# Transformer layer with two SwiGLU feed-forwards around sparse and sliding-window attention

A Trainium2 kernel in Tile, and a series of changes to it. Each change is traced through the code, then its result is given.

The kernel keeps most activations in SBUF and forms fp32-grade products from three fp32r matmuls on high and low halves. `Weights` streams weight blocks: a DMA into one of four "raw" tiles, a ScalarE copy for the high part, a subtract for the low part, and a ring of four slots in `W.hi` and `W.lo`. Blocks planned as early are split during the first feed-forward, stored to DRAM by the generator `W.early`, and copied back by `W.fetch`. In the attention part a Python `Schedule` fixes the emission order of projections, attention units and the gate fillers of `gate_early`, whose `z` outputs borrow "raw" tiles on their way to `zd`. The merge, the second feed-forward and the final norm follow in code order, with semaphores derived from the tile accesses.

## The inputs

The reference program's inputs, by name, type and shape:

~~~text
x: float32 [1, 512, 1024]
positions: int32 [1, 512]
norm_ffn1: float32 [1, 1024]
ffn1_gate: float32 [1, 1024, 2816]
ffn1_up: float32 [1, 1024, 2816]
ffn1_down: float32 [1, 2816, 1024]
norm_mix: float32 [1, 1024]
w_in: float32 [1, 1024, 3992]
cmp_pe_k: float32 [1, 32, 64]
cmp_k_w1: float32 [1, 2048, 256]
cmp_k_w2: float32 [1, 256, 64]
cmp_pe_v: float32 [1, 32, 64]
cmp_v_w1: float32 [1, 2048, 256]
cmp_v_w2: float32 [1, 256, 64]
swa_sinks: float32 [1, 8]
w_branch_a: float32 [1, 512, 1024]
w_branch_b: float32 [1, 512, 1024]
w_out: float32 [1, 1024, 1024]
norm_ffn2: float32 [1, 1024]
ffn2_gate: float32 [1, 1024, 2816]
ffn2_up: float32 [1, 1024, 2816]
ffn2_down: float32 [1, 2816, 1024]
norm_final: float32 [1024]
~~~

## The kernel

This version passes the check below. Parts that the changes do not touch are left out, as marked.

~~~python
import math
from contextlib import ExitStack
import concourse.bass as bass
import concourse.tile as tile
from concourse import mybir
from concourse._compat import with_exitstack
F32 = mybir.dt.float32
F32R = mybir.dt.float32r
I32 = mybir.dt.int32
AF = mybir.ActivationFunctionType
OP = mybir.AluOpType
AX = mybir.AxisListType
S = 512
D = 1024
KD = D // 128
DFF = 2816
NF = DFF // 128
EPS = 1e-6
THIRDS = ((0, 8), (8, 16), (16, 22))
WIN = 3992
C_Q, C_KC, C_SLC, C_WIN, C_GATE, C_SQ, C_SK, C_GA, C_GB = 0, 512, 768, 1024, 1280, 1304, 1816, 1944, 2968
BIG = 1e30
GB_EARLY = KD
NEVER = 1e9
LAST_ROWS = 0, 1, 4, 5, 2, 3
LAST_ORDER = 0, 1, 4, 5, 2, 3
TOP = 3e38
PI = 3.1415925
HALF_PI = math.pi / 2
TWO_PI = 2 * math.pi
MAGIC = 1.5 * 2.0 ** 23
# ... lines 32 to 39 left out
WRAP = math.remainder(65536.0, TWO_PI)
TWO_PI_PARTS = parts(TWO_PI)
WRAP_PARTS = parts(WRAP)
def f32(ap):
    return ap.bitcast(F32)
class Weights:
    SLOTS = 4
    AHEAD = 2
    RAW = 4
    def __init__(self, tc, ctx):
        self.nc = tc.nc
        self.raw_pool = ctx.enter_context(tc.tile_pool(name="wraw", bufs=self.RAW))
        pool = ctx.enter_context(tc.tile_pool(name="wring", bufs=1))
        self.hi = pool.tile([128, self.SLOTS, 8, 128], F32R, name="whi")
        self.lo = pool.tile([128, self.SLOTS, 8, 128], F32R, name="wlo")
        self.tc = tc
        self.blocks = []
        self.stored = {}
        self.raw = []
        self.apart = {}
        self.prepped = 0
        self.pos = 0
    def plan(self, ap, nk, early=False):
        if early:
            i = len(self.blocks)
            self.stored[i] = self.tc.dram_tile([2, 128, nk, 128], F32, name="early%d" % i)
        self.blocks.append((ap, nk))
    def early(self, pool):
        raw, out = {}, {}
        order = sorted(self.stored)
        for n in range(len(order) + 2):
            if n >= 2:
                i = order[n - 2]
                for part in range(2):
                    self.nc.sync.dma_start(self.stored[i][part], f32(out.pop((i, part))))
            if n < len(order):
                i = order[n]
                ap, nk = self.blocks[i]
                raw[i] = pool.tile([128, nk, 128], F32, name="eraw")
                self.nc.sync.dma_start(raw[i], ap)
            if 1 <= n <= len(order):
                i = order[n - 1]
                nk = self.blocks[i][1]
                hi, lo = (pool.tile([128, nk, 128], F32R, name=x) for x in ("ehi", "elo"))
                src = raw.pop(i)
                self.nc.scalar.copy(hi, src)
                self.nc.vector.tensor_tensor(lo, src, f32(hi), op=OP.subtract)
                out[i, 0], out[i, 1] = hi, lo
            yield
    def fetch(self, i):
        for part, w in enumerate(self.place(i)):
            self.nc.sync.dma_start(f32(w[:, :self.blocks[i][1]]), self.stored[i][part])
    def load(self, n):
        while len(self.raw) <= n and len(self.raw) < len(self.blocks):
            if len(self.raw) in self.stored:
                self.raw.append(None)
                continue
            ap, nk = self.blocks[len(self.raw)]
            t = self.raw_pool.tile([128, 8, 128], F32, name="raw")
            self.nc.sync.dma_start(t[:, :nk], ap)
            self.raw.append(t)
    def place(self, i):
        s = i % self.SLOTS
        return self.apart[i] if i in self.apart else (self.hi[:, s], self.lo[:, s])
    def high(self, i, k0, k1):
        self.nc.scalar.copy(self.place(i)[0][:, k0:k1], self.raw[i][:, k0:k1])
    def low(self, i, k0, k1, engine):
        hi, lo = (w[:, k0:k1] for w in self.place(i))
        engine.tensor_tensor(lo, self.raw[i][:, k0:k1], f32(hi), op=OP.subtract)
    def split(self, i, k0, k1):
        self.high(i, k0, k1)
        self.low(i, k0, k1, self.nc.vector)
    def prep(self, n):
        while self.prepped <= n and self.prepped < len(self.blocks):
            i = self.prepped
            self.load(i + self.RAW - 1)
            self.split(i, 0, self.blocks[i][1])
            self.prepped += 1
    def prep_pair(self):
        i = self.prepped
        if i > self.pos + 3:
            return
        self.load(i + self.RAW - 1)
        for k in range(0, self.blocks[i][1], 4):
            for b in range(2):
                self.split(i + b, k, k + 4)
        self.prepped += 2
        self.load(i + self.RAW + 1)
    def next(self):
        i = self.pos
        self.prep(i + self.AHEAD)
        self.pos += 1
        return self.place(i)
    def next_pair(self):
        i = self.pos
        assert i % 2 == 0
        self.prep(i + 1 + self.AHEAD)
        self.pos += 2
        s = i % self.SLOTS
        return self.hi[:, s:s + 2], self.lo[:, s:s + 2]
def flat(t):
    return t.rearrange("p a b -> p (a b)")
def dram(ap, offset, pattern):
    return bass.AP(tensor=ap.tensor, offset=ap.offset + offset, ap=pattern)
def cols(w, width, r0, nk, c0, n):
    return dram(w, r0 * width + c0, [[width, 128], [128 * width, nk], [1, n]])
class Ring:
    def __init__(self, n):
        self.at, self.count, self.where = [0.0] * n, 0, {}
    def ready(self):
        return self.at[self.count % len(self.at)]
    def take(self, key):
        self.where[key] = i = self.count % len(self.at)
        self.count += 1
        self.at[i] = NEVER
    def give(self, key, at):
        self.at[self.where.pop(key)] = at
class Task:
    def __init__(self, us, emit, take, give, rank):
        self.us, self.emit, self.take, self.give, self.rank = us, emit, take, give, rank
        self.left, self.next, self.ready = 0, [], 0.0
class Schedule:
    SEM = 0.15
    def __init__(self, **clocks):
        self.clock = {"pe": 0.0, "act": 0.0, "dve": 0.0, "pool": 0.0, **clocks}
        self.tasks = []
    def add(self, us, emit, after=(), take=(), give=(), rank=0):
        t = Task(us, emit, take, give, rank)
        t.seq = len(self.tasks)
        for p in after:
            if p is not None:
                t.left += 1
                p.next.append(t)
        self.tasks.append(t)
        return t
    def run(self):
        ready = [t for t in self.tasks if t.left == 0]
        for _ in self.tasks:
            best = None
            for t in ready:
                at = t.ready
                for ring, _ in t.take:
                    at = max(at, ring.ready())
                least = min(t.us.values())
                for e, us in t.us.items():
                    start = max(at, self.clock[e])
                    key = (start + us - least, t.rank, t.seq)
                    if best is None or key < best[0]:
                        best = key, t, e, start + us
            _, t, e, end = best
            assert end < NEVER
            for ring, key in t.take:
                ring.take(key)
            for ring, key in t.give:
                ring.give(key, end)
            self.clock[e] = end
            t.emit(e) if len(t.us) > 1 else t.emit()
            ready.remove(t)
            for n in t.next:
                n.left -= 1
                n.ready = max(n.ready, end + (0.0 if e in n.us and len(n.us) == 1 else self.SEM))
                if n.left == 0:
                    ready.append(n)
@with_exitstack
def layer(ctx, tc, a, out):
    nc = tc.nc
    tensor, scalar, vector, gpsimd = nc.tensor, nc.scalar, nc.vector, nc.gpsimd
    const = ctx.enter_context(tc.tile_pool(name="const", bufs=1))
    main = ctx.enter_context(tc.tile_pool(name="main", bufs=1))
    psum = ctx.enter_context(tc.tile_pool(name="psum", bufs=2, space=bass.MemoryType.PSUM))
    W = Weights(tc, ctx)
    ctx.enter_context(tc.manual_schedule())
    turn = [0]
    def acc(filler=True):
        turn[0] += 1
        return psum.tile([128, 512], F32, name="acc" if filler else ("acc", "o", "s")[turn[0] % 3])
    def tbank(dtype=F32):
        return psum.tile([128, 4, 128], dtype, name="tp")
    def pool(name, bufs=1, side="left"):
        return tc.tile_pool(name=name, bufs=bufs, side=side, reuse_waits="tile")
    def mm(out, lhsT, rhs, start, stop):
        tensor.matmul(out, lhsT, rhs, start=start, stop=stop)
    def split(hi, lo, src):
        scalar.copy(hi, src)
        vector.tensor_tensor(lo, src, f32(hi), op=OP.subtract)
    def plan_ffn(n, begun=0, rows=()):
        for f0, f1 in THIRDS:
# ... lines 227 to 233 left out
            for d in range(KD):
                W.plan(cols(a[f"ffn{n}_down"], D, f0 * 128, f1 - f0, d * 128, 128), f1 - f0)
    def plan_in(c0, n, early=False):
        for c in range(c0, c0 + n, 128):
            W.plan(cols(a["w_in"], WIN, 0, KD, c, 128), KD, early)
    def plan_compress(n, r, early=False):
        for c in range(2):
            W.plan(cols(a[n], 256, r * 1024, 8, c * 128, 128), 8, early)
# ... lines 242 to 265 left out
    uh = main.tile([128, KD, S], F32R, name="uh")
    ul = main.tile([128, KD, S], F32R, name="ul")
    G = main.tile([128, 16, S], F32R, name="G")
    sqacc = main.tile([128, S], F32, name="sqacc")
    r_b = main.tile([128, S], F32, name="r_b")
    ident = const.tile([128, 128], F32, name="ident")
    ident_r = const.tile([128, 128], F32R, name="ident_r")
    ones = const.tile([128, 128], F32, name="ones")
    mhalf = const.tile([128, 4], F32, name="mhalf")
# ... lines 275 to 278 left out
    cols_c = const.tile([128, 68], F32, name="cols_c")
# ... lines 280 to 282 left out
    cos = const.tile([128, 5, 64], F32, name="cos")
    sin = const.tile([128, 5, 64], F32, name="sin")
    w2 = const.tile([128, 2, 2, 64], F32, name="w2")
    sink = const.tile([128, 2, 8], F32, name="sink")
    mask_n = const.tile([128, 512], F32, name="mask_n")
    mask_s = const.tile([128, 256], F32, name="mask_s")
    mask_c = const.tile([128, 4, 32], F32, name="mask_c")
    seen = const.tile([128, 1], F32, name="seen")
    fold = const.tile([128, 192], F32, name="fold")
# ... lines 292 to 307 left out
    def rope_tables(p):
        inv = p.tile([128, 32], F32, name="inv")
        nc.scalar.dma_start(inv, dram(a["inv_freq"], 0, [[0, 128], [1, 32]]))
        pc = p.tile([128, 1], I32, name="pc")
# ... lines 312 to 314 left out
        p5 = p.tile([128, 5], F32, name="p5")
        vector.tensor_copy(p5[:, :4], pos)
        vector.tensor_copy(p5[:, 4:5], pc)
        def t(name):
            return p.tile([128, 5, 32], F32, name=name)
# ... lines 320 to 322 left out
        def times_rounded(dst, src, by):
            vector.tensor_scalar(dst, src, by, MAGIC, op0=OP.mult, op1=OP.add)
            vector.tensor_scalar(dst, dst, MAGIC, None, op0=OP.subtract)
        def less(dst, f, part, src):
            vector.scalar_tensor_tensor(dst, f, -part, src, op0=OP.mult, op1=OP.add)
# ... lines 328 to 353 left out
    def norm_in(d, norm):
        g = gains[:, norm, d:d + 1]
        scalar.activation(uh[:, d], h[:, d], AF.Identity, scale=g)
        vector.scalar_tensor_tensor(ul[:, d], h[:, d], g, f32(uh[:, d]), op0=OP.mult, op1=OP.subtract)
        square(d)
    def square(d):
        if d == 0:
            gpsimd.tensor_tensor(sqacc, h[:, d], h[:, d], op=OP.mult)
        else:
            sq = temp.tile([128, S], F32, name="turn_a")
            gpsimd.tensor_tensor(sq, h[:, d], h[:, d], op=OP.mult)
            gpsimd.tensor_tensor(sqacc, sqacc, sq, op=OP.add)
    def norm_col():
        ps = tbank()
        for t in range(4):
            mm(ps[:, 0, t:t + 1], sqacc[:, t * 128:(t + 1) * 128], ones[:, :1], True, True)
        return col_of(ps[:, 0, :4])
    def col_of(sums):
        v = temp.tile([128, 4], F32, name="nv", bufs=1)
        vector.tensor_scalar(v, sums, 1.0 / D, EPS, op0=OP.mult, op1=OP.add)
        y = temp.tile([128, 4], F32, name="ny", bufs=1)
        gpsimd.tensor_tensor(y, v, mhalf, op=OP.pow)
        b = temp.tile([128, 4], F32, name="nb", bufs=1)
        vector.tensor_tensor(b, y, y, op=OP.mult)
        vector.tensor_tensor(b, b, v, op=OP.mult)
        vector.tensor_scalar(b, b, -0.5, 1.5, op0=OP.mult, op1=OP.add)
        col = temp.tile([128, 4], F32, name="rcol", bufs=1)
# ... lines 381 to 390 left out
    def mm3(ps, w, x, n, amid=None):
        (wh, wl), (xh, xl) = w, x
        for k in range(n):
            if amid is not None and k == n * 3 // 4:
                amid()
            mm(ps, wh[:, k], xh(k), k == 0, False)
            mm(ps, wh[:, k], xl(k), False, False)
            mm(ps, wl[:, k], xh(k), False, k == n - 1)
    u_in = (lambda k: uh[:, k]), (lambda k: ul[:, k])
    g_in = (lambda k: G[:, k]), (lambda k: G[:, 8 + k])
    def swiglu(pg, pu, j):
        z = temp.tile([128, S], F32, name="z")
        vector.tensor_tensor(z, pg, r_b, op=OP.mult)
        s = temp.tile([128, S], F32, name="s")
        scalar.activation(s, z, AF.Silu)
        t = temp.tile([128, S], F32, name="t")
        vector.tensor_tensor(t, pu, r_b, op=OP.mult)
        g = temp.tile([128, S], F32, name="g")
        vector.tensor_tensor(g, s, t, op=OP.mult)
        split(G[:, j], G[:, 8 + j], g)
    def ffn(after, begun=(), side=None, finish=None, sums=None, early=None):
        norm = {}
        def col():
            norm["col"] = norm_col() if sums is None else col_of(sums)
        def rows():
            norm_rows(norm["col"])
            for j, b in enumerate(begun):
                swiglu(*b, j)
        for third, (f0, f1) in enumerate(THIRDS):
            for f in range(f0 + (len(begun) if f0 == 0 else 0), f1):
                first = f == len(begun)
                pg = acc(False)
                mm3(pg, W.next(), u_in, KD, col if first else None)
                pu = acc(False)
                mm3(pu, W.next(), u_in, KD, rows if first else None)
                if third == 2 and finish is not None:
                    next(finish)
                swiglu(pg, pu, f - f0)
                if side is not None:
                    next(side, None)
                if early is not None:
                    next(early, None)
            if third == 2 and finish is not None:
                for _ in finish:
                    pass
                return
            for d in range(KD):
                po = acc(False)
                mm3(po, W.next(), g_in, f1 - f0)
                vector.scalar_tensor_tensor(h[:, d], po, 0.5, h[:, d], op0=OP.mult, op1=OP.add)
                if early is not None and d % 2:
                    next(early, None)
                if third == 2:
                    after(d)
    hd = tc.dram_tile([KD, 128, S], F32, name="hd")
    with pool("h1") as h_pool, pool("temp1", 2) as temp, pool("tables") as tables, ExitStack() as starting:
        start = starting.enter_context(pool("start"))
        h = h_pool.tile([128, KD, S], F32, name="h")
        x = start.tile([128, 4, D], F32, name="x")
        rows = tables.tile([128, 128], F32, name="rows")
        posi = tables.tile([128, 128], I32, name="posi")
        w_in0 = start.tile([128, KD, 2, 256], F32, name="w_in0")
        nc.scalar.dma_start(rows[0:8], dram(a["norm_ffn1"], 0, [[128, 8], [1, 128]]))
        for d0, d1 in ((0, 1), (1, 2), (2, 4), (4, 6), (6, 8)):
# ... lines 455 to 467 left out
        def rows_in(n):
            ps = tbank()
            tensor.transpose(ps[:, 0, :n], rows[:n], ident[:n, :n])
            vector.tensor_copy(cols_c[:, :n], ps[:, 0, :n])
# ... lines 472 to 491 left out
        sums0 = tables.tile([128, 4], F32, name="sums0")
        x_sq = start.tile([128, D], F32, name="x_sq")
        def sum_squares(t):
            scalar.activation(x_sq, x[:, t], AF.Square, accum_out=sums0[:, t:t + 1])
        PAIRS = [(f, m) for f in range(2) for m in range(2)]
        def begin(pairs, k):
            for n in range(3):
                for f, m in pairs:
                    s = 2 * f + m
                    w = (W.hi, W.hi, W.lo)[n][:, s, k]
                    mm(begun[f][m], w, (uh, ul, uh)[n][:, k], k == 0 and n == 0, k == KD - 1 and n == 2)
        x_in(0)
        x_in(1)
        vector.tensor_copy(ident_r, ident)
        for d in range(KD - 2):
            begin(PAIRS, d)
            x_in(d + 2)
            if d >= 2:
                sum_squares(d - 2)
        W.load(2)
        load_rest()
        for pairs, d in ((PAIRS[:2], 6), (PAIRS[:2], 7), (PAIRS[2:], 6), (PAIRS[2:], 7)):
# ... lines 514 to 528 left out
        def to_mix(d):
            norm_in(d, 1)
            nc.sync.dma_start(hd[d], h[:, d])
        starting.close()
        with pool("stage", 2) as stage:
            ffn(to_mix, begun, side_work(), sums=sums0, early=W.early(stage))
    with ExitStack() as mixing:
        temp = mixing.enter_context(pool("temp2", 2))
        qk = mixing.enter_context(pool("qk"))
        ks_t = qk.tile([128, 2, S], F32R, name="ks_t")
        vs = qk.tile([128, 4, 128], F32R, name="vs")
        kc_t = qk.tile([128, 2, 64], F32R, name="kc_t")
        vc = qk.tile([64, 2, 128], F32R, name="vc")
        gate = qk.tile([128, 4, 24], F32, name="gate")
        nrow = qk.tile([128, 4], F32, name="nrow")
        att_stack = mixing.enter_context(ExitStack())
        kvp = att_stack.enter_context(pool("kv"))
        k_t = kvp.tile([128, 2, 2, 2, S], F32R, name="k_t")
        v = kvp.tile([128, 2, 4, 2, 128], F32R, name="v")
        att = att_stack.enter_context(pool("att", side="right"))
        pbuf = att.tile([128, 3, 4 * S], F32, name="pbuf")
        pts = att.tile([128, 2, 2, S], F32R, name="pts")
# ... lines 551 to 555 left out
        SQ, NQ = 0, 8
        blk = [G[:, i:i + 4].rearrange("p n (j c) -> p (n j) c", c=128) for i in (8, 12)]
        def heads(ps, n=64):
            return ps.rearrange("p t (a d) -> p t a d", d=n)
# ... lines 560 to 568 left out
        kcv_ps = [psum.tile([128, 512], F32, name=n)[:, None, :256] for n in "ooss"]
# ... lines 570 to 577 left out
            if k == 6:
                norm_rows(col)
                vector.tensor_scalar(nrow, col, -1.0, None, op0=OP.mult)
                rb = col[:, :, None].to_broadcast([128, 4, 64])
                for table in (cos, sin):
                    vector.tensor_tensor(table[:, :4], table[:, :4], rb, op=OP.mult)
        W.prep_pair()
        for t in range(4):
            kcv_done(t, kcv_ps[t])
        plan = Schedule(act=3.0, dve=5.0)
        r_acc, r_o, r_s, r_tp = (Ring(2) for _ in range(4))
        r_turn, r_ql, r_pt, r_up = Ring(2), Ring(1), Ring(2), Ring(1)
        r_p, r_pw, r_pc, r_z = Ring(3), Ring(2), Ring(2), Ring(3)
        PREP, FILL, FETCH = -2, 9000, 5.0
        engine = {"dve": vector, "pool": gpsimd}
        fill = [None]
        used, prepped, loaded = {}, {}, {}
        def task(engines, emit, after=(), **kw):
            if isinstance(engines, tuple):
                engines = {engines[0]: engines[1]}
            return plan.add(engines, emit, [x for x in after if x is not None], **kw)
        def either(us):
            return {"dve": us + 0.06, "pool": 2 * us + 0.1}
        last_low = [None]
        def prepare(first, n):
            for half in range(2):
                for i in range(first, first + n):
                    if i in W.stored:
                        if half == 0:
                            prepped[i, 0] = prepped[i, 1] = task(("sp", FETCH), lambda i=i: W.fetch(i),
                                                                 (used.get(i - W.SLOTS),), rank=PREP)
                        continue
                    if i < W.prepped:
                        prepped[i, half] = None
                        continue
                    nk = W.blocks[i][1] // 2
                    k = slice(half * nk, half * nk + nk)
                    us = nk * 128 / 960 + 0.07
                    if i - 1 in W.stored or i - 2 in W.stored:
                        loaded[i] = task(("sp", 2.0), lambda i=i: W.load(i), (used.get(i - W.SLOTS - 1),), rank=PREP)
                    t = task(("act", us), lambda i=i, k=k: W.high(i, k.start, k.stop),
                             (used.get(i - W.SLOTS), loaded.get(i)), rank=PREP)
                    def low(e, i=i, k=k, half=half):
                        W.low(i, k.start, k.stop, engine[e])
                        if half and i + 1 < pos[0]:
                            W.load(i + W.RAW)
                    x = prepped[i, half] = task(either(us), low, (t, last_low[0] if half else None), rank=PREP)
                    if half:
                        last_low[0] = x
        pos = [W.pos]
        def take_blocks(n):
            first = pos[0]
            pos[0] += n
            prepare(first, n)
            s = first % W.SLOTS
            if n == 2:
                return first, W.hi[:, s:s + 2], W.lo[:, s:s + 2]
            return first, W.hi[:, s], W.lo[:, s]
        def filler(us, emit, after, **kw):
            fill[0] = task(("pe", us), emit, (fill[0], *after), rank=FILL, **kw)
            return fill[0]
        class Bank:
            def get(self, name, dtype=F32, shape=(128, 512)):
                if not hasattr(self, "ps"):
                    self.ps = psum.tile(list(shape), dtype, name=name)
                return self.ps
        def project(done):
            first, hi, lo = take_blocks(2)
            for t0 in (0, 2):
                b = Bank()
                for t in range(2):
                    ts = slice((t0 + t) * 128, (t0 + t) * 128 + 128)
                    for k in range(0, KD, 2):
                        def emit(t=t, k=k, ts=ts, b=b):
                            ps = b.get("acc").rearrange("p (t c) -> p t c", t=2)
                            for j in (k, k + 1):
                                mm(ps[:, t], uh[:, j, ts], hi[:, :, j], j == 0, False)
                                mm(ps[:, t], uh[:, j, ts], lo[:, :, j], False, False)
                                mm(ps[:, t], ul[:, j, ts], hi[:, :, j], False, j == KD - 1)
                        x = filler(0.65, emit, (prepped[first, k // 4], prepped[first + 1, k // 4]),
                                   take=[(r_acc, b)] if t == 0 and k == 0 else ())
                used[first] = used[first + 1] = x
                done(t0, lambda b=b: b.ps.rearrange("p (t c) -> p t c", t=2), b, x)
        def rope(src, t0, nt, nh):
            n = nt * nh * 64
            o, b = (temp.tile([128, S], F32, name=x)[:, :n].rearrange("p (t a d) -> p t a d", t=nt, a=nh)
# ... lines 664 to 672 left out
        def rope_tasks(src, t0, nt, nh, key, x, give=()):
            r = Turned()
            us = nt * nh * 64 * 1.17e-3
            def mults():
                r.o, r.b = rope(src(), t0, nt, nh)
            x = task(("dve", 2 * us + 0.1), mults, (x,), take=[(r_turn, key)], give=give, rank=-1)
            x2 = task(either(us), lambda e: engine[e].tensor_tensor(r.o, r.o, r.b, op=OP.add), (x,), rank=-1)
            return r, x, x2
        q_ready, k_ready, kw_ready, v_ready = {}, {}, [None], {}
        def key_high(dst, src):
            scalar.activation(dst, src, AF.Identity, scale=-0.125)
        def key_low(dst, src, high):
            vector.scalar_tensor_tensor(dst, src, -0.125, f32(high), op0=OP.mult, op1=OP.subtract)
        def keys_turn(dup, x, dst):
            b = Bank()
            def turn():
                ps = b.get("tp", F32, (128, 4, 128))
                for t in range(4):
                    tensor.transpose(ps[:, t], dup[:, t], ident)
            t = task(("pe", 0.45), turn, x, take=[(r_tp, b)], rank=-1)
            hi = task(("act", 0.5), lambda: key_high(dst[:, 0], flat(b.ps)), (t,), rank=-1)
            lo = task(("dve", 0.62), lambda: key_low(dst[:, 1], flat(b.ps), dst[:, 0]),
                      (hi,), give=[(r_tp, b)], rank=-1)
            return t, lo
# ... lines 697 to 702 left out
                def v_high():
                    for t in range(2):
                        scalar.activation(v[:, ty, t0 + t, :, 0:64], p()[:, t, 2:4], AF.Identity,
                                          scale=col[:, t0 + t:t0 + t + 1])
                vh = task(("act", 0.5), v_high, (x,), rank=-1)
                r, x1, x2 = rope_tasks(lambda: p()[:, :, 0:2], t0, 2, 2, key, x)
                def v_low():
                    for t in range(2):
                        vector.scalar_tensor_tensor(v[:, ty, t0 + t, :, 64:128], p()[:, t, 2:4],
                                                    col[:, t0 + t:t0 + t + 1], f32(v[:, ty, t0 + t, :, 0:64]),
                                                    op0=OP.mult, op1=OP.subtract)
                v_ready[ty, t0] = task(("dve", 0.5), v_low, (x1, vh), give=[(r_acc, b)], rank=-1)
                def dup():
                    d = kdup[place][:, t0:t0 + 2].rearrange("p t g (two d) -> p t g two d", two=2)
                    for t in range(2):
                        scalar.copy(d[:, t], r.o[:, t, :, None, :].to_broadcast([128, 2, 2, 64]))
# ... lines 719 to 726 left out
        def q_done(slot0, wait=()):
            def done(t0, ps, b, x):
# ... lines 729 to 731 left out
                def high():
                    s.ql = temp.tile([128, 2, 4, 128], F32R, name="ql", bufs=1)
                    scalar.copy(s.ql[..., 0:64], r.o)
# ... lines 735 to 740 left out
                    def turn(t=t, bank=bank):
                        p = bank.get("tp", F32R, (128, 4, 128))
                        for hd in range(4):
                            tensor.transpose(p[:, hd], s.ql[:, t, hd], ident_r)
# ... lines 745 to 753 left out
            def v_high():
                for t in range(2):
                    scalar.activation(vs[:, t0 + t:t0 + t + 1, 0:64], ps()[:, t:t + 1, 64:128], AF.Identity,
                                      scale=col[:, t0 + t:t0 + t + 1])
            def v_low():
                for t in range(2):
                    vector.scalar_tensor_tensor(vs[:, t0 + t:t0 + t + 1, 64:128], ps()[:, t:t + 1, 64:128],
                                                col[:, t0 + t:t0 + t + 1], f32(vs[:, t0 + t:t0 + t + 1, 0:64]),
                                                op0=OP.mult, op1=OP.subtract)
            def gate_exp():
                for t in range(2):
                    scalar.activation(gate[:, t0 + t], ps()[:, t, 128:152], AF.Exp, scale=nrow[:, t0 + t:t0 + t + 1])
# ... lines 766 to 770 left out
            def dup():
                scalar.copy(sk_dup[:, t0:t0 + 2].rearrange("p t (two d) -> p t two d", two=2),
                            r.o[:, :, 0, None, :].to_broadcast([128, 2, 2, 64]))
            gates["dup", t0] = task(("act", 0.4), dup, (x2,), give=[(r_turn, key)], rank=-1)
            if t0 == 2:
                def invert():
                    vector.tensor_scalar(gate, gate, 1.0, None, op0=OP.add)
                    vector.reciprocal(gate, gate)
                gates["ready"] = task(("dve", 0.9), invert, (gates[0], gates[2]), rank=-1)
                dup_free[1], kw_ready[0] = keys_turn(sk_dup, (gates["dup", 0], gates["dup", 2]), ks_t)
        def compress_in(ix):
            out = []
            for g in range(2):
                bank, key = Bank(), ("cmp", ix, g)
                s = Turned()
                def turn(g=g, bank=bank):
                    ps = bank.get("tp", F32, (128, 4, 128))
                    for t in range(4):
                        tensor.transpose(ps[:, t], kcv[:, t, 2 * ix + g], ident)
# ... lines 790 to 792 left out
                def add(bank=bank, s=s):
                    s.full = temp.tile([128, S], F32, name="turn_a").rearrange("p (j b) -> p j b", j=16)
# ... lines 795 to 814 left out
                def emit(j=j):
                    ps = b.get("acc")[:, :256]
                    for i in (j, j + 1):
                        mm(ps, blk[ix][:, r * 8 + i], hi[:, :, i], i == 0, False)
                        mm(ps, blk[ix][:, r * 8 + i], lo[:, :, i], False, i == 7)
# ... lines 820 to 830 left out
            def sums():
                ps = bank.get("tp", F32, (128, 4, 128))
                for c in range(2):
                    mm(ps[:, c, 0:64], hid[:, c * 128:c * 128 + 128], s2, True, True)
            x = task(("pe", 0.3), sums, (x,), take=[(r_tp, bank)], rank=-1)
            def poly():
                vector.tensor_copy(gx, bank.ps[:, 0:2, 0:64])
                vector.tensor_tensor(gy, gx, gx, op=OP.mult)
                vector.tensor_scalar(gy, gy, 0.044715, 1.0, op0=OP.mult, op1=OP.add)
                vector.tensor_tensor(gy, gy, gx, op=OP.mult)
# ... lines 841 to 843 left out
            def product():
                vector.tensor_scalar(gx, gx, 0.5, None, op0=OP.mult)
                vector.scalar_tensor_tensor(gy, gy, 1.0, gx, op0=OP.add, op1=OP.mult)
# ... lines 847 to 851 left out
                def second():
                    bank2.get("tp", F32, (128, 4, 128))
                    for c in range(2):
                        mm(o(), gy[:, c], w2[:, 0, c], c == 0, c == 1)
# ... lines 856 to 864 left out
                def across():
                    tensor.transpose(bank3.get("tp", F32, (128, 4, 128))[:, 0, 0:64], kr, ident[0:64, 0:64])
# ... lines 867 to 872 left out
                def second():
                    bank2.get("tp", F32, (128, 4, 128))
                    for g in range(2):
                        for c in range(2):
                            mm(bank2.ps[0:32, g, 0:64], gy[:, c, g * 32:g * 32 + 32], w2[:, 1, c], c == 0, c == 1)
# ... lines 878 to 885 left out
        def gate_early(d):
# ... lines 887 to 889 left out
                def emit(k=k):
                    ps = b.get("acc")
                    mm(ps, hi[:, k], uh[:, k], k == 0, False)
                    mm(ps, hi[:, k], ul[:, k], False, False)
                    mm(ps, lo[:, k], uh[:, k], False, k == KD - 1)
                x = filler(0.65, emit, (prepped[first, k // 4],), take=[(r_acc, b)] if k == 0 else ())
            used[first] = x
            def out():
                z = flat(W.raw_pool.tile([128, 8, 128], F32, name="raw"))[:, :S]
                scalar.copy(z, b.ps)
                nc.sync.dma_start(zd[d], z)
# ... lines 901 to 919 left out
        def nsa_units(g, order=range(4)):
            for i in order:
                o = Bank()
                for ty in (0, 1, 2):
# ... lines 924 to 940 left out
                    yield u
        def swa_units(half):
            for i in range(4):
                u = Unit()
# ... lines 945 to 967 left out
        def least(u, hs, b):
            if u.ty == 2:
                u.sm = att.tile([128, 4, 32], F32, name="sm", bufs=2)
# ... lines 971 to 1008 left out
        def begin(u):
            u.m, u.sum, u.c = (att.tile([128, 4], F32, name=x, bufs=6) for x in ("m", "sum", "c"))
            if u.ty == 3:
                u.e = att.tile([128, 4], F32, name="e", bufs=3)
                u.p = pbuf[:, 0, p_turn[3] * 1024:p_turn[3] * 1024 + 4 * u.n].rearrange("p (a n) -> p a n", a=4)
                p_turn[3] ^= 1
            elif u.ty == 2:
                u.p = att.tile([128, 4, 32], F32, name="pc", bufs=2)
# ... lines 1017 to 1019 left out
        def attend(units):
            s_last = t_last = v_last = None
            for n, u in enumerate(units):
# ... lines 1023 to 1026 left out
                for h0 in range(0, 4, per):
# ... lines 1028 to 1030 left out
                    def s_emit(u=u, hs=hs, b=b, first=first):
                        if first:
                            begin(u)
                        scores(u, hs, b)
                    pe_us = 0.45 if u.ty == 2 else per * 2 * max(0.107, u.n / 2400)
                    after = [s_last, q_ready[u.slot], u.k_ready]
                    if first and u.ty < 2:
                        u.order = nsa_count[0]
                        nsa_count[0] += 1
                        after += {0: swa_turns, 1: p_free, 2: kcv_turns}.get(u.order, [])
                    s_last = task(("pe", pe_us), s_emit, after, rank=rank,
                                  take=[(r_s, b)] + ([(ring, u)] if first else []))
                    x = task(("dve", 0.65 if u.ty == 2 else per * (u.n * 0.9e-3 + 0.15)),
                             lambda u=u, hs=hs, b=b: least(u, hs, b), (s_last,), rank=rank,
                             give=[(r_s, b)] if u.ty == 2 else ())
                    x = task(("act", per * (0.24 + u.n * 0.83e-3)), lambda u=u, hs=hs, b=b: exps(u, hs, b), (x,),
                             rank=rank, give=[] if u.ty == 2 else [(r_s, b)])
                    x = task(("dve", 0.5 if u.ty == 2 else 0.15), lambda u=u, hs=hs: invert(u, hs),
# ... lines 1049 to 1055 left out
                for kb in range(u.nb):
                    b = Bank()
                    p = Turned()
                    def t_emit(u=u, kb=kb, b=b, w=w):
                        ps = b.get("tp", F32, (128, 4, 128))
                        for hd in range(4):
                            tensor.transpose(ps[:w, hd], u.p[:, hd, kb * w:kb * w + w], ident)
                    t_last = task(("pe", 0.45), t_emit, (t_last, *cs), rank=rank, take=[(r_tp, b)],
                                  give=[(ring, u)] if kb == u.nb - 1 else ())
                    if u.ty == 3 and kb == u.nb - 1:
                        swa_turns.append(t_last)
                    def high(b=b, p=p, w=w):
                        p.both = pts[0:64, pt_turn[0], 0]
                        p.hi = pts[:w, pt_turn[0], 0]
                        p.lo = pts[:, pt_turn[0], 1] if w == 128 else p.both[32:64]
                        pt_turn[0] ^= 1
                        scalar.copy(p.hi, flat(b.ps)[:w])
                    def low(b=b, p=p, w=w):
                        vector.tensor_tensor(p.lo, flat(b.ps)[:w], f32(p.hi), op=OP.subtract)
                    hi = task(("act", 0.5), high, (t_last,), rank=rank, take=[(r_pt, p)])
                    lo = task(("dve", 0.62), low, (hi,), rank=rank, give=[(r_tp, b)])
                    def value(u=u, kb=kb, p=p):
                        o = u.o.get("o")
                        if u.ty == 2:
                            mm(o, u.v(kb), p.both, False, True)
                            return
                        mm(o, u.v(kb), p.hi, kb == 0 and u.first, False)
                        mm(o, u.v(kb), p.lo, False, kb == u.nb - 1 and u.last)
                    v_last = task(("pe", 0.22 if u.ty == 2 else 0.43), value, (v_last, lo, *u.v_ready), rank=rank,
                                  give=[(r_pt, p)],
                                  take=[(r_o, u.o)] if kb == 0 and u.first else ())
                if not u.last:
                    continue
                t = Turned()
                def up(u=u, t=t):
                    t.up = att.tile([64, 2, 2, 128], F32, name="up")
                    scalar.copy(t.up.rearrange("p a b c -> p (a b c)"), u.o.ps[64:128])
                def add(u=u, t=t):
                    t.o = att.tile([128, 2, 128], F32, name="osum")
                    x = u.o.ps.rearrange("p (a b c) -> p a b c", a=2, b=2)
                    for odd in range(2):
                        vector.tensor_tensor(t.o[odd * 64:odd * 64 + 64], x[0:64, :, odd], t.up[:, :, odd], op=OP.add)
                x = task(("act", 0.5), up, (v_last,), rank=rank, take=[(r_up, t)])
                x = task(("dve", 0.7), add, (x,), rank=rank, give=[(r_o, u.o)])
                x = task(("act", 0.32), lambda u=u, t=t: scalar.copy(G[:, u.slot, 0:256], flat(t.o)), (x,), rank=rank)
                task(either(0.33), lambda e, u=u, t=t: engine[e].tensor_tensor(
                    G[:, u.slot, 256:512], flat(t.o), f32(G[:, u.slot, 0:256]), op=OP.subtract), (x,), rank=rank,
                    give=[(r_up, t)])
        nsa_count, swa_turns = [0], []
        attend([*swa_units(0), *swa_units(1), *nsa_units(0), *nsa_units(1, (3, 2, 1, 0))])
        plan.clock["sp"] = 0.0
        plan.run()
        W.pos = pos[0]
        W.prepped = pos[0] + 2
        W.load(W.pos + 3)
        att_stack.close()
        h_pool = ctx.enter_context(pool("h2", side="right"))
        h = h_pool.tile([128, KD, S], F32, name="h")
        def view(slot0, part):
            return lambda k: G[:, slot0 + 4 * (k // 2):slot0 + 4 * (k // 2) + 4,
                               part * 256 + k % 2 * 128:part * 256 + k % 2 * 128 + 128]
        a_in, b_in = (view(NQ, 0), view(NQ, 1)), (view(SQ, 0), view(SQ, 1))
        with pool("merge", 2, side="right") as mp:
            mh, ml = (mp.tile([128, KD, S], F32R, name=n, bufs=1) for n in ("mh", "ml"))
            def load_z(d):
                z = mp.tile([128, S], F32, name="z%d" % (d // KD))
                nc.sync.dma_start(z, zd[d])
                gpsimd.tensor_tensor(z, z, r_b, op=OP.mult)
                return z
            za, zb = load_z(0), load_z(KD) if GB_EARLY else None
            for d in range(KD):
# ... lines 1127 to 1130 left out
                if d >= GB_EARLY:
                    gates_z[1] = mp.tile([128, S], F32, name="z1")
                    ps = acc(False)
                    mm3(ps, W.next(), u_in, KD)
                    vector.tensor_tensor(gates_z[1], ps, r_b, op=OP.mult)
                elif d + 1 < GB_EARLY:
                    zb = load_z(KD + d + 1)
                for z, x in zip(gates_z[::-1], (b_in, a_in)):
                    scalar.activation(z, z, AF.Sigmoid)
                    ps = acc(False)
                    mm3(ps.rearrange("p (t c) -> p t c", t=4), W.next(), x, 4)
                    vector.tensor_tensor(z, z, ps, op=OP.mult)
                y, z = gates_z
                vector.tensor_tensor(y, y, z, op=OP.add)
                split(mh[:, d], ml[:, d], y)
            m_in = (lambda k: mh[:, k]), (lambda k: ml[:, k])
            for d in range(KD):
                ps = acc(False)
                mm3(ps, W.next(), m_in, KD)
                vector.tensor_tensor(h[:, d], ps, h[:, d], op=OP.add)
                norm_in(d, 2)
    with pool("temp3", 2) as temp, pool("end") as end:
        o_t = end.tile([128, 4, D], F32, name="o_t")
        g_b = end.tile([128, D], F32, name="g_b")
        nc.sync.dma_start(g_b, dram(a["norm_final"], 0, [[0, 128], [1, D]]))
        apart = end.tile([128, 2, 2, 8, 128], F32R, name="apart")
# ... lines 1157 to 1159 left out
        def residual(d):
            ps = tbank()
            for t in range(4):
                tensor.transpose(ps[:, t], h[:, d, t * 128:(t + 1) * 128], ident)
            scalar.copy(o_t[:, :, d * 128:(d + 1) * 128], ps)
        def finish():
            for f in range(6):
                for d in range(2 * f, min(2 * f + 2, KD)):
                    residual(d)
                if f == 4:
                    W.prep(base + 1)
                    W.load(base + 5)
                if f == 5:
                    for j in (4, 5, 2):
# ... lines 1174 to 1176 left out
            for t in range(4):
                ts = slice(t * 128, t * 128 + 128)
                sums = temp.tile([128, 2], F32, name="sums")
                for half in range(2):
                    cs = slice(half * 512, half * 512 + 512)
                    ps = acc(False)
                    for n, b in enumerate(LAST_ORDER):
# ... lines 1184 to 1190 left out
                    sq = temp.tile([128, 512], F32, name="z")
                    scalar.activation(sq, y, AF.Square, accum_out=sums[:, half:half + 1])
                    if half == 0:
                        first = temp.tile([128, 1], F32, name="first")
                        vector.tensor_scalar(first, sums[:, 0:1], 1.0 / D, EPS, op0=OP.mult, op1=OP.add)
                        gpsimd.tensor_tensor(y, y, g_b[:, cs], op=OP.mult)
                m, p, b, col = (temp.tile([128, 1], F32, name=n) for n in ("fv", "fy", "fb", "fcol"))
                vector.tensor_scalar(m, sums[:, 1:2], 1.0 / D, first, op0=OP.mult, op1=OP.add)
                gpsimd.tensor_tensor(p, m, mhalf[:, 0:1], op=OP.pow)
                vector.scalar_tensor_tensor(b, p, m, p, op0=OP.mult, op1=OP.mult)
                vector.tensor_scalar(b, b, -0.5, 1.5, op0=OP.mult, op1=OP.add)
# ... lines 1202 to 1209 left out
_INS = ["x", "positions", "norm_ffn1", "ffn1_gate", "ffn1_up", "ffn1_down", "norm_mix", "w_in", "cmp_pe_k",
        "cmp_k_w1", "cmp_k_w2", "cmp_pe_v", "cmp_v_w1", "cmp_v_w2", "swa_sinks", "w_branch_a", "w_branch_b",
        "w_out", "norm_ffn2", "ffn2_gate", "ffn2_up", "ffn2_down", "norm_final"]
_OUT = (1, S, D)
def kernel(**inputs):
# ... lines 1215 to 1221 left out
    for n, v in given.items():
        arrays[f"in_{n}_dram"] = v
        aps[n] = nc.dram_tensor(f"in_{n}_dram", v.shape, mybir.dt.from_np(v.dtype), kind="ExternalInput").ap()
    out = nc.dram_tensor("out_0_dram", _OUT, F32, kind="ExternalOutput").ap()
# ... lines 1226 to 1230 left out
~~~

## The check

Each version is built for the chip and then run in the instruction-level simulator with its race detector on. The run must end, and the outputs must be finite and agree with the reference within bounds. A version can fail by a data race (a PSUM bank conflict among them), a semaphore race, a deadlock, NaN or inf, wrong values, a read of memory that it has not written, or a refusal by the build. The simulator fills memory that was never written with NaN and refuses most reads of bytes that still belong to an earlier tile. Tile gives a tile its slot at its first write; tiles of one tag take their slots in the order in which the code first writes them, while other ready work may be reordered; a deadlock over slots is found when the kernel is built.

## Change 1, to the kernel above

~~~diff
--- before.py
+++ after.py
@@ -89,6 +89,7 @@
     def fetch(self, i):
         for part, w in enumerate(self.place(i)):
             self.nc.sync.dma_start(f32(w[:, :self.blocks[i][1]]), self.stored[i][part])
+        self.load(i + self.RAW)
     def load(self, n):
         while len(self.raw) <= n and len(self.raw) < len(self.blocks):
             if len(self.raw) in self.stored:
@@ -591,7 +592,7 @@
         PREP, FILL, FETCH = -2, 9000, 5.0
         engine = {"dve": vector, "pool": gpsimd}
         fill = [None]
-        used, prepped, loaded = {}, {}, {}
+        used, prepped = {}, {}
         def task(engines, emit, after=(), **kw):
             if isinstance(engines, tuple):
                 engines = {engines[0]: engines[1]}
@@ -613,13 +614,11 @@
                     nk = W.blocks[i][1] // 2
                     k = slice(half * nk, half * nk + nk)
                     us = nk * 128 / 960 + 0.07
-                    if i - 1 in W.stored or i - 2 in W.stored:
-                        loaded[i] = task(("sp", 2.0), lambda i=i: W.load(i), (used.get(i - W.SLOTS - 1),), rank=PREP)
-                    t = task(("act", us), lambda i=i, k=k: W.high(i, k.start, k.stop),
-                             (used.get(i - W.SLOTS), loaded.get(i)), rank=PREP)
+                    t = task(("act", us), lambda i=i, k=k: W.high(i, k.start, k.stop), (used.get(i - W.SLOTS),),
+                             rank=PREP)
                     def low(e, i=i, k=k, half=half):
                         W.low(i, k.start, k.stop, engine[e])
-                        if half and i + 1 < pos[0]:
+                        if half:
                             W.load(i + W.RAW)
                     x = prepped[i, half] = task(either(us), low, (t, last_low[0] if half else None), rank=PREP)
                     if half:
@@ -1107,7 +1106,6 @@
         plan.run()
         W.pos = pos[0]
         W.prepped = pos[0] + 2
-        W.load(W.pos + 3)
         att_stack.close()
         h_pool = ctx.enter_context(pool("h2", side="right"))
         h = h_pool.tile([128, KD, S], F32, name="h")
~~~

The change drops the separate load tasks and the W.load after plan.run, and lets W.fetch and every second-half low call W.load(i + W.RAW). Two things are to be checked: whether W.raw[i] holds a loaded tile whenever W.high(i) is emitted, and whether the four "raw" slots, shared by these loads and by gate_early's z tiles under Ring(3), always come free without a circular wait.

`prepare` makes `W.high(i)` wait for `used.get(i - W.SLOTS)`, a filler that itself waits for `prepped[i - 4, 1]`. That task is a second-half `low` or a `W.fetch`, and each now calls `W.load` with (i - 4) + 4 = i. Where block i - 4 is prepared in the plan, `W.raw[i]` is filled before `high(i)` is emitted. This place holds.

Tag "raw" has `RAW = 4` slots. Let P be the final `pos[0]`; by `W.prepped = pos[0] + 2` the plan also prepares P and P + 1. Without the test `i + 1 < pos[0]`, preparing P loads through P + 4, so P + 1 to P + 4 fill all four slots. Preparing P + 1 re-takes the slot it frees, for P + 5.

The preparation of P + 1 waits for no filler later than those of block P - 3, so late `gate_early` outputs are still to come. `scalar.copy(z, b.ps)` then needs a fifth slot. Each holder is released only after a `W.high` or `W.split` copy behind it on ScalarE, whose instructions `tc.manual_schedule()` keeps in the order in which the kernel wrote them. Both "acc" banks stay unread, so the next filler stops too: a circle.

Verdict: it deadlocks.

Result: the version deadlocked.

~~~text
DeadlockException: Deadlock detected!
Tile raw_6145 (needed by I-6146, InstTensorCopy from kernel.py::898) is waiting for a slot of tag 'raw' (without tag= or offset=, a tile's tag is its name) of pool 'wraw' (bufs=4); all of that tag's slots are held by raw_6020, raw_6052, raw_6084, raw_6121.
Tile acc_6175 (needed by I-6176, InstMatmult from kernel.py::222) is waiting for a slot of tag 'acc' (without tag= or offset=, a tile's tag is its name) of pool 'psum' (bufs=2); all of that tag's slots are held by acc_6107, acc_6141.
If the tiles on a line above must be live at the same time, raise bufs= for their tag or give some of them another tag.
  line 1224, in kernel: with tile.TileContext(nc) as tc:
~~~

## Change 2, to the kernel above

~~~diff
--- before.py
+++ after.py
@@ -89,6 +89,7 @@
     def fetch(self, i):
         for part, w in enumerate(self.place(i)):
             self.nc.sync.dma_start(f32(w[:, :self.blocks[i][1]]), self.stored[i][part])
+        self.load(i + self.RAW)
     def load(self, n):
         while len(self.raw) <= n and len(self.raw) < len(self.blocks):
             if len(self.raw) in self.stored:
@@ -587,11 +588,11 @@
         plan = Schedule(act=3.0, dve=5.0)
         r_acc, r_o, r_s, r_tp = (Ring(2) for _ in range(4))
         r_turn, r_ql, r_pt, r_up = Ring(2), Ring(1), Ring(2), Ring(1)
-        r_p, r_pw, r_pc, r_z = Ring(3), Ring(2), Ring(2), Ring(3)
+        r_p, r_pw, r_pc, r_z = Ring(3), Ring(2), Ring(2), Ring(2)
         PREP, FILL, FETCH = -2, 9000, 5.0
         engine = {"dve": vector, "pool": gpsimd}
         fill = [None]
-        used, prepped, loaded = {}, {}, {}
+        used, prepped = {}, {}
         def task(engines, emit, after=(), **kw):
             if isinstance(engines, tuple):
                 engines = {engines[0]: engines[1]}
@@ -613,13 +614,11 @@
                     nk = W.blocks[i][1] // 2
                     k = slice(half * nk, half * nk + nk)
                     us = nk * 128 / 960 + 0.07
-                    if i - 1 in W.stored or i - 2 in W.stored:
-                        loaded[i] = task(("sp", 2.0), lambda i=i: W.load(i), (used.get(i - W.SLOTS - 1),), rank=PREP)
-                    t = task(("act", us), lambda i=i, k=k: W.high(i, k.start, k.stop),
-                             (used.get(i - W.SLOTS), loaded.get(i)), rank=PREP)
+                    t = task(("act", us), lambda i=i, k=k: W.high(i, k.start, k.stop), (used.get(i - W.SLOTS),),
+                             rank=PREP)
                     def low(e, i=i, k=k, half=half):
                         W.low(i, k.start, k.stop, engine[e])
-                        if half and i + 1 < pos[0]:
+                        if half:
                             W.load(i + W.RAW)
                     x = prepped[i, half] = task(either(us), low, (t, last_low[0] if half else None), rank=PREP)
                     if half:
@@ -1107,7 +1106,6 @@
         plan.run()
         W.pos = pos[0]
         W.prepped = pos[0] + 2
-        W.load(W.pos + 3)
         att_stack.close()
         h_pool = ctx.enter_context(pool("h2", side="right"))
         h = h_pool.tile([128, KD, S], F32, name="h")
~~~

The change moves raw loading into W.fetch and every second-half low, removes the load tasks and the W.load after plan.run, and cuts r_z to Ring(2). Two things are to be checked: whether the four "raw" slots serve the loads ahead and gate_early's z tiles without a circular wait, and whether W.raw[i] holds a loaded tile whenever W.high(i) is emitted.

`Ring(2)` is a list of modelled times inside `Schedule`; it reserves no "raw" slot, and each `z` still takes one of the four at its `scalar.copy(z, b.ps)`. Every prepared block i, through `W.fetch` or `low`, now calls `W.load(i + W.RAW)`. With P the final `pos[0]`, blocks P - 3, P - 2, P - 1 and P bring in P + 1, P + 2, P + 3 and P + 4. These are four tiles in four slots while `gate_early` outputs remain. The low of P + 1 frees one slot and loads P + 5 into it in the same call.

A `z` copy emitted in that stretch finds no slot. P + 1 is freed only after `W.high(P + 1)`, and P + 2 onward only after `W.split` calls traced behind `plan.run()`. Those copies stand behind the `z` copy on ScalarE, whose instructions `tc.manual_schedule()` keeps in the order in which the kernel wrote them. The blocked bank and the next block's bank use up the two "acc" slots, and the following filler matmul waits as well.

`W.high(i)` itself waits for a filler of block i - 4, and where that block is prepared in the plan, its preparation loaded `W.raw[i]`; that place is in order.

Verdict: it deadlocks.

Result: the version deadlocked.

~~~text
DeadlockException: Deadlock detected!
Tile raw_6113 (needed by I-6114, InstTensorCopy from kernel.py::898) is waiting for a slot of tag 'raw' (without tag= or offset=, a tile's tag is its name) of pool 'wraw' (bufs=4); all of that tag's slots are held by raw_6020, raw_6049, raw_6081, raw_6111.
Tile acc_6141 (needed by I-6142, InstMatmult from kernel.py::222) is waiting for a slot of tag 'acc' (without tag= or offset=, a tile's tag is its name) of pool 'psum' (bufs=2); all of that tag's slots are held by acc_6075, acc_6116.
If the tiles on a line above must be live at the same time, raise bufs= for their tag or give some of them another tag.
  line 1224, in kernel: with tile.TileContext(nc) as tc:
~~~

## Change 3, to the kernel above

~~~diff
--- before.py
+++ after.py
@@ -1107,7 +1107,6 @@
         plan.run()
         W.pos = pos[0]
         W.prepped = pos[0] + 2
-        W.load(W.pos + 3)
         att_stack.close()
         h_pool = ctx.enter_context(pool("h2", side="right"))
         h = h_pool.tile([128, KD, S], F32, name="h")
@@ -1141,7 +1140,7 @@
                     mm3(ps.rearrange("p (t c) -> p t c", t=4), W.next(), x, 4)
                     vector.tensor_tensor(z, z, ps, op=OP.mult)
                 y, z = gates_z
-                vector.tensor_tensor(y, y, z, op=OP.add)
+                gpsimd.tensor_tensor(y, y, z, op=OP.add)
                 split(mh[:, d], ml[:, d], y)
             m_in = (lambda k: mh[:, k]), (lambda k: ml[:, k])
             for d in range(KD):
~~~

The change removes the W.load after plan.run and moves the add of the two gated branches from vector to gpsimd. Two things are to be checked: whether W.prep loads W.raw for each block from W.prepped onward before W.split reads it, and whether the gpsimd add takes only SBUF operands and finishes before split reads y, without a circular wait against load_z.

After `plan.run()`, `W.pos = pos[0]` and `W.prepped = pos[0] + 2`. The first `W.next()` of the merge calls `self.prep(i + self.AHEAD)` with i = `pos[0]`, so the first block split is `pos[0] + 2`. `prep` runs `self.load(i + self.RAW - 1)` before `self.split`, and `load` loops until `len(self.raw)` exceeds i + 3. `W.raw[i]` is thus loaded without the removed line. Tiles i to i + 3 fill four slots; these come free from blocks up to i - 1, whose splits are traced earlier, and from `z` tiles, each of which ends with its DMA to `zd`.

In the add, `y` and `z` are tiles of `mp`, a pool opened without `space`, so they lie in SBUF; the PSUM operand stays with `vector.tensor_tensor(z, z, ps, op=OP.mult)`. `split` reads `y` on ScalarE and VectorE, and both reads get a semaphore wait on the gpsimd write.

Tag "z1" has two buffers. `zb = load_z(KD + d + 1)` re-uses the tile of turn d - 1, whose last reader is that turn's add. That add precedes the new multiply on gpsimd and needs only instructions traced before it, so no circle forms.

Verdict: it passes the check.

Result: the version passed the check.

## Change 4, to the kernel above

~~~diff
--- before.py
+++ after.py
@@ -428,8 +428,6 @@
                 swiglu(pg, pu, f - f0)
                 if side is not None:
                     next(side, None)
-                if early is not None:
-                    next(early, None)
             if third == 2 and finish is not None:
                 for _ in finish:
                     pass
@@ -438,8 +436,6 @@
                 po = acc(False)
                 mm3(po, W.next(), g_in, f1 - f0)
                 vector.scalar_tensor_tensor(h[:, d], po, 0.5, h[:, d], op0=OP.mult, op1=OP.add)
-                if early is not None and d % 2:
-                    next(early, None)
                 if third == 2:
                     after(d)
     hd = tc.dram_tile([KD, 128, S], F32, name="hd")
~~~

The change removes from ffn both calls that advance the early generator, while the caller still passes W.early(stage). Two things are to be checked: whether the pool "stage" can be opened and closed around ffn with the tiles that W.early then allocates in it, and whether every W.stored[i][part] is written before W.fetch copies it into W.hi and W.lo.

`early` in `Weights` is a generator: its body contains `yield`, so calling `W.early(stage)` runs none of it. The two removed `next(early, None)` lines in `ffn` were the only places that advanced it. None of the tiles "eraw", "ehi" and "elo" is then allocated. The pool "stage" opens and closes around `ffn` without them, which disturbs nothing.

`plan` with `early=True` creates `self.stored[i]` as a DRAM tile `[2, 128, nk, 128]` and writes nothing to it. Its one writer is `self.nc.sync.dma_start(self.stored[i][part], f32(out.pop((i, part))))`, inside the generator that never starts.

`prepare` still finds `i in W.stored` and schedules `W.fetch(i)`, which copies each `self.stored[i][part]` into `W.hi` and `W.lo`. With no earlier write of that DRAM tile the DMA has no store to wait on, so it runs and reads unwritten memory. For a block with nk = 8, part 0 is 128 * 8 * 128 = 131072 elements, every one NaN in the simulator.

Verdict: it produces NaN or inf.

Result: the version produced NaN or inf.

~~~text
NonfiniteError: early78_76 has 131072 nan elements, 100%
~~~
